# A change to a kernel

A Trainium2 kernel in raw Bass. Each change is traced through the code before it is run; then its result is given, and at the end why.

## The inputs

From the reference program:

~~~python
D_MODEL = 1024
BATCH = 1
SEQ = 256
DEPTH = 2
CHUNK = 64
N_A_LAYERS = DEPTH // 2
N_B_LAYERS = DEPTH - N_A_LAYERS
GMLP_BLOCK = 128
GMLP_WIDTH = D_MODEL
GMLP_GROUPS = 8
GMLP_GROUP_DIM = GMLP_WIDTH // GMLP_GROUPS
N_HEADS = 16
HEAD_DIM = D_MODEL // N_HEADS
LEFT_CHUNKS = 8
BAND = (LEFT_CHUNKS + 1) * CHUNK
PAD = LEFT_CHUNKS * CHUNK
REL_CLIP = 128
REL_SIZE = 2 * REL_CLIP + 1
D_FF = ((8 * D_MODEL // 3 + 127) // 128) * 128
CONV_WIDTH = 3
EPS = 1e-6
NEG_INF = -1e30
PLE_DIM = 256
SB_HEADS = 8
SB_HEAD_DIM = 64
SB_WIDTH = SB_HEADS * SB_HEAD_DIM
RW_HEADS = 8
RW_HEAD_DIM = 64
RW_WIDTH = RW_HEADS * RW_HEAD_DIM
RW_DECAY_LORA = 64
RW_AAA_LORA = 64
RW_GATE_LORA = 160
RW_GN_EPS = 64e-5
RW_IN = 3 * RW_WIDTH + RW_DECAY_LORA + RW_AAA_LORA + RW_GATE_LORA
HYB_IN = 3 * SB_WIDTH + RW_IN
HYB_OUT = SB_WIDTH + RW_WIDTH
MLA_HEADS = 16
MLA_NOPE = 64
MLA_ROPE = 32
MLA_V = 64
MLA_Q_RANK = 384
MLA_KV_RANK = 256
MLA_DOWN = MLA_Q_RANK + MLA_KV_RANK + MLA_ROPE
def setup_inputs(seed=0):
    out = dict(first_inputs(seed))
    for name, value in second_inputs(seed + 1).items():
        if name != "x":
            out[name + "_2"] = value
    return out
def setup_inputs(seed=0):
    import zlib
    import numpy as np
    out = dict(_drawn_inputs(seed))
    spreads = {}
    factors = {'a_v_norm_g': 5.007,
     'a_b_s': 7.592,
     'kv_norm_g': 8.0,
     'b_norm_g': 8.0,
     'f_conv_b': 5.26,
     'ffn_conv_b_2': 8.0,
     'ple_gate_norm_2': 5.866,
     'rw_a0_2': 4.227,
     'rw_k_k_2': 2.999,
     'rw_ln_w_2': 3.168,
     'rw_ln_b_2': 8.0,
     'mla_q_norm_2': 8.0,
     'mla_kv_norm_2': 5.198}
    for name, (base, spread) in spreads.items():
        noise = np.random.default_rng([zlib.crc32(name.encode()), seed]).standard_normal(out[name].shape)
        drawn = base * np.exp(spread * noise) if base else spread * noise
        out[name] = __import__('jax').numpy.asarray(drawn.astype(out[name].dtype))
    for name, factor in factors.items():
        out[name] = (out[name] * factor).astype(out[name].dtype)
    return out
~~~

## The kernel

This version passes the check below. Parts that the changes do not touch are left out, as marked.

~~~python
from contextlib import ExitStack
import numpy as np
import concourse.bass as bass
from concourse import mybir
F32 = mybir.dt.float32
F32R = mybir.dt.float32r
I32 = mybir.dt.int32
ALU = mybir.AluOpType
ACT = mybir.ActivationFunctionType
AX_X = mybir.AxisListType.X
P = 128
T = 256
D = 1024
KD = D // P
# ... lines 15 to 17 left out
CHUNK = 16 * P
RING = 4
AHEAD = 3
# ... lines 21 to 24 left out
HEADS = 16
SB_HEADS = 8
RBLK = 4
RCH = 64
NRCH = T // RCH
MLA_SCALE = 96 ** -0.5
# ... lines 31 to 36 left out
C0, NCH = {}, 0
for _name, _n in _PLAN:
    C0[_name] = NCH
# ... lines 40 to 48 left out
VC, NV = {}, 0
for _name, _n in _VECS:
    VC[_name] = NV
    NV += _n
# ... lines 53 to 58 stand in the diff
    with ExitStack() as ctx:
        def sem(name):
            return ctx.enter_context(nc.semaphore(name))
        def sb(name, shape, dt=F32, where=ctx):
            return where.enter_context(nc.sbuf_tensor(name, shape, dt))
        raw = [sb(f"raw{i}", [P, CHUNK]) for i in range(RING)]
        w_hi = [sb(f"w_hi{i}", [P, CHUNK], F32R) for i in range(RING)]
        w_lo = [sb(f"w_lo{i}", [P, CHUNK], F32R) for i in range(RING)]
        hT = sb("hT", [P, KD, T])
        vec = sb("vec", [P, NV])
        eye_ones = sb("eye_ones", [P, 2 * P])
# ... lines 70 to 72 left out
        xB = sb("xB", [P, KD, 2, T], F32R)
        with ExitStack() as ph:
            xt = sb("xt", [P, KD, T], where=ph)
            xA = sb("xA", [P, KD, 2, T], F32R, ph)
            with ExitStack() as f:
# ... lines 78 to 83 stand in the diff
                wsT = sb("wsT", [P, KD, P], where=f)
                bsb = sb("bsb", [P, KD, P], where=f)
                gm_junk = sb("gm_junk", [P, T], where=f)
                gm_sum = sb("gm_sum", [P, 8], where=f)
# ... lines 88 to 94 stand in the diff
                at_pt = [sb(f"at_pt{i}", [P, 384], where=f) for i in range(2)]
                at_st = sb("at_st", [P, 3, 2 * HEADS], where=f)
# ... lines 97 to 109 left out
            ml_bias, ml_fold = ml_con[:, 0:256], ml_con[:, 256:384]
# ... lines 111 to 122 stand in the diff
                w0b = sb("w0b", [P, 512], where=f)
                wlal = sb("wlal", [P, T], where=f)
                gl = sb("gl", [P, 2, T], where=f)
                pend = sb("pend", [P, RBLK, NRCH], where=f)
                om_mu = sb("om_mu", [P, 15], where=f)
# ... lines 128 to 134 stand in the diff
                    sb_lm = sb("sb_lm", [P, 2, 384], where=g)
                slot += [sb(f"slot{i}", [P, RBLK, T], where=f) for i in range(3, 12)]
# ... lines 137 to 142 left out
        ps = ctx.enter_context(nc.psum_tensor("ps", [P, 8, 512], F32))
        eye, ones = eye_ones[:, 0:P], eye_ones[:, P:2 * P]
        def half(bank, h):
            return ps[:, bank, T * h:T * h + T]
        def col(name, j=0, n=1):
            return vec[:, VC[name] + j:VC[name] + j + n]
# ... lines 149 to 156 left out
        raw_landed = [sem(f"raw_landed{i}") for i in range(RING)]
# ... lines 158 to 164 stand in the diff
        sq_made = sem("sq_made")
        ss_summed = sem("ss_summed")
# ... lines 167 to 179 left out
        hid_hi, hid_lo = sem("hid_hi"), sem("hid_lo")
# ... lines 181 to 192 stand in the diff
                             "sb_mixed", "sb_hi", "sb_lo")]
# ... lines 194 to 200 left out
            sem(n) for n in ("ch_x", "ch_xs", "ch_u", "ch_us", "ch_s", "ch_st", "ch_y")]
# ... lines 202 to 209 stand in the diff
        up_done, ml_evac, ml_rope, fold_done, kr_spread = [
# ... lines 211 to 225 left out
            def mark(self, ins):
                ins.then_inc(self.s, 1)
                self.n += 1
                return self.n
            def wait(self, n=None):
                self.eng.wait_ge(self.s, self.n if n is None else n)
        class Chunk:
            def __init__(self, first, it=None):
                self.first, self.it, self.slot = first, it, first % RING
            def count(self, more):
                return self.first + more if self.it is None else self.it * RING + (self.first + more)
            def landed(self):
                n = 16 * (self.first // RING + 1)
                return n if self.it is None else self.it * 16 + n
            def ahead(self):
                if self.it is None and self.first + AHEAD >= NCH:
                    return None
                return Chunk(self.first + AHEAD, self.it)
        ends_chunk = {7: C0["ml_q"] + 2, 11: C0["ml_k"], 15: C0["ml_k"] + 1, 19: C0["ml_v"]}
        def wait_up(eng, g):
            if g in ends_chunk:
                eng.wait_ge(chunk_used, ends_chunk[g] + 1)
            else:
# ... lines 249 to 255 stand in the diff
                    sp.wait_ge(lo_made, it * RING + (s + 1 - RING))
                    src = stream[bass.ds(it * RING + s, 1)].rearrange("a p n -> p (a n)")
                    sp.dma_start(raw[s][:], src).then_inc(raw_landed[s], 16)
            for c in range(NCH // RING * RING, NCH):
                sp.wait_ge(lo_made, c + 1 - RING)
                sp.dma_start(raw[c % RING][:], stream[c]).then_inc(raw_landed[c % RING], 16)
            for b in range(4):
                sp.wait_ge(xt_made, FINAL_XT + 2 * b + 2)
                sp.dma_start(out[:, 2 * b:2 * b + 2], xt[:, 2 * b:2 * b + 2]).then_inc(stored, 16)
            sp.wait_ge(stored, 64)
        @block.gpsimd
        def _(pool):
# ... lines 268 to 294 stand in the diff
            own = Own(act, act_own)
            def split_hi(c):
                if c is None:
                    return
# ... lines 299 to 323 stand in the diff
                def linear(acc, bank, q, off):
                    for b in range(2):
                        j = 2 * q + b if isinstance(q, int) else q * 2 + b
                        last = nc.scalar.activation(acc[:, b, :], half(bank, b), ACT.Identity,
                                                    bias=dcol(f"cb{f}", j, off),
# ... lines 329 to 361 left out
                d0 = C0[f"dn{f}"]
# ... lines 363 to 368 stand in the diff
                h0, m0 = HEADS * a, KD * a
                def exponent(h):
                    act.wait_ge(max_made, h0 + h + 1)
                    for t, (lo, hi) in enumerate(((0, P), (P, 384))):
                        last = nc.scalar.activation(pr[h % 3][:, lo:hi], pr[h % 3][:, lo:hi], ACT.Exp, scale=-1.0,
                                                    bias=st[:, 0, 2 * h + t:2 * h + t + 1],
                                                    accum_out=st[:, 1, 2 * h + t:2 * h + t + 1])
                    last.then_inc(exp_made, 1)
                def copy_turned(h):
                    act.wait_ge(prob_turned, h0 + h + 1)
                    if h >= 2:
                        act.wait_ge(mixed, h0 + h - 1)
                    nc.scalar.activation(pt[h % 2][:], ps[:, 2 + h % 2, 0:384], ACT.Copy).then_inc(turned_copied, 1)
                def round_o(m):
                    act.wait_ge(mixed, h0 + 2 * m + 2)
                    nc.scalar.activation(xB[:, m, 0, :], half(4 + m % 4, 0), ACT.Copy).then_inc(o_hi, 1)
                for i in range(HEADS + 4):
                    if i < HEADS:
                        exponent(i)
                    if 2 <= i <= HEADS + 1:
# ... lines 389 to 404 stand in the diff
                if g < 4:
                    dst = vnat[:, :, T * g:T * g + T]
                else:
                    dst = uT[:, 2 * (g - 4):2 * (g - 4) + 2, :]
                nc.scalar.activation(dst, ps[:, g % 4, :].rearrange("p (b t) -> p b t", b=2),
                                     ACT.Gelu_apprx_tanh).then_inc(gm_evac, 1)
                if g == 4:
                    act.wait_ge(gm_sums, 1)
# ... lines 413 to 420 stand in the diff
            round_x(OUT_KV, xB)
            round_x(OUT_Q, xA)
            for g in range(12):
                split_hi(Chunk(C0["at_k"] + g).ahead())
# ... lines 425 to 442 stand in the diff
            square_norm(N_HY)
            round_x(OUT_HY, xA)
            c0 = C0["hy"]
            def log_parts(u):
# ... lines 447 to 451 left out
                own.wait()
                own.mark(nc.scalar.activation(buf, buf, ACT.Exp, scale=-1.0))
                own.wait()
                nc.scalar.activation(buf, buf, ACT.Ln, bias=1.0).then_inc(stick_made, 1)
            def weights(u):
                act.wait_ge(arg_made, u + 1)
                nc.scalar.activation(sb_ls[u % 2][:], sb_ls[u % 2][:], ACT.Exp).then_inc(w_made, 1)
# ... lines 459 to 465 stand in the diff
                act.wait_ge(chunk_used, c0 + g + 1)
                two = ps[:, g % 3, :].rearrange("p (b t) -> p b t", b=2)
# ... lines 468 to 476 stand in the diff
# ... lines 477 to 533 left out
            for b in range(2):
                act.wait_ge(y_var, b + 1)
                own.mark(nc.scalar.activation(slot[14][:, 2 * b:2 * b + 2, :],
                                              ps[:, b, :].rearrange("p (b t) -> p b t", b=2), ACT.Ln,
                                              bias=col("gn_eps")))
                own.wait()
                nc.scalar.activation(slot[14][:, 2 * b:2 * b + 2, :], slot[14][:, 2 * b:2 * b + 2, :], ACT.Exp,
                                     scale=-0.5).then_inc(y_rstd, 1)
            for b in range(2):
# ... lines 543 to 557 stand in the diff
                for b in range(4):
                    if b < 3:
# ... lines 560 to 570 stand in the diff
                    split_hi(c.ahead())
# ... lines 572 to 578 stand in the diff
            round_x(OUT_ML, xA)
            act.wait_ge(cs_arg, 1)
            nc.scalar.activation(ml_cs[:], ml_ang, ACT.Sin).then_inc(cs_made, 1)
            c0 = C0["ml_d"]
# ... lines 583 to 600 left out
            for g in range(20):
# ... lines 602 to 605 left out
                if g < 8:
                    ins = nc.scalar.activation(ml_q[0:64, 2 * g:2 * g + 2, :], two[0:64], ACT.Copy, scale=-MLA_SCALE)
                elif g < 16:
                    ins = nc.scalar.activation(ml_k[0:64, 2 * (g - 8):2 * (g - 8) + 2, :], two[0:64], ACT.Copy)
                else:
                    t, n = divmod(g - 16, 2)
# ... lines 612 to 619 stand in the diff
            square_norm(N_FIN2)
        @block.vector
        def _(dve):
            own = Own(dve, dve_own)
            def link(ins):
                own.mark(ins)
                own.wait()
            def split_lo(c):
                if c is None:
                    return
                dve.wait_ge(hi_made, c.count(1))
                nc.vector.tensor_tensor(w_lo[c.slot][:], raw[c.slot][:], w_hi[c.slot][:].bitcast(F32),
                                        ALU.subtract).then_inc(lo_made, 1)
            def only_split(name, n):
                for j in range(n):
                    split_lo(Chunk(C0[name] + j).ahead())
# ... lines 636 to 642 left out
            def rest_x(o, dst, u):
                lo, hi = UNITS[u]
                dve.wait_ge(x_hi_made, 5 * o + u + 1)
# ... lines 646 to 658 stand in the diff
                                        ALU.add).then_inc(h_updated, 1)
            def add_projection(name):
                for g in range(4):
                    split_lo(Chunk(C0[name] + g).ahead())
                    dve.wait_ge(chunk_used, C0[name] + g + 1)
                    add_quarter(g, 4 + g)
            def ffn(f):
# ... lines 666 to 717 left out
                d0 = C0[f"dn{f}"]
# ... lines 719 to 724 stand in the diff
# ... lines 725 to 729 left out
            def attention(a, pr, st, bias):
                h0, m0 = HEADS * a, KD * a
                def biased_max(h):
                    dve.wait_ge(scored, h0 + h + 1)
                    if h >= 3:
                        dve.wait_ge(prob_turned, h0 + h - 2)
                    for t, (lo, hi) in enumerate(((0, P), (P, 384))):
                        last = nc.vector.tensor_tensor_reduce(
                            pr[h % 3][:, lo:hi], ps[:, h % 2, lo:hi], bias(h, t), 1.0, 3e38, ALU.add, ALU.min,
                            st[:, 0, 2 * h + t:2 * h + t + 1])
                    last.then_inc(max_made, 1)
                def normalise(h):
                    dve.wait_ge(exp_made, h0 + h + 1)
                    link(nc.vector.reciprocal(st[:, 2, 2 * h:2 * h + 2], st[:, 1, 2 * h:2 * h + 2]))
                    for t, (lo, hi) in enumerate(((0, P), (P, 384))):
                        last = nc.vector.tensor_scalar(pr[h % 3][:, lo:hi], pr[h % 3][:, lo:hi],
                                                       st[:, 2, 2 * h + t:2 * h + t + 1], None, ALU.mult)
                    last.then_inc(prob_made, 1)
                def rest_o(m):
                    dve.wait_ge(o_hi, m0 + m + 1)
                    nc.vector.tensor_tensor(xB[:, m, 1, :], half(4 + m % 4, 0), xB[:, m, 0, :].bitcast(F32),
                                            ALU.subtract).then_inc(o_lo, 1)
                for i in range(HEADS + 5):
                    if i < HEADS:
                        biased_max(i)
                    if 1 <= i <= HEADS:
# ... lines 756 to 767 stand in the diff
                    dve.wait_ge(gm_evac, g + 1)
                    for t in range(2):
# ... lines 770 to 772 left out
                        own.wait()
# ... lines 774 to 973 left out
            for b in range(2):
                dve.wait_ge(ro_hi, b + 1)
                nc.vector.tensor_tensor(xB[:, 4 + 2 * b:6 + 2 * b, 1, :], slot[15][:, 2 * b:2 * b + 2, :],
                                        xB[:, 4 + 2 * b:6 + 2 * b, 0, :].bitcast(F32), ALU.subtract).then_inc(ro_lo, 1)
            add_projection("hy_o")
            root(N_FF2)
            scale_x(OUT_FF2, xA, "ff_norm0")
            ffn(2)
# ... lines 982 to 990 stand in the diff
                dve.wait_ge(e_std, i + 1)
                link(nc.vector.reciprocal(pl_rs[:, 2:4], pl_rs[:, 0:2]))
                for t in range(2):
# ... lines 994 to 1004 stand in the diff
                    dve.wait_ge(g_on, 4 * i + g + 1)
                    link(nc.vector.tensor_tensor(pl_sg[g % 2][:], pl_sg[g % 2][:], pl_e[:, 2 * g:2 * g + 2, :], ALU.mult))
                    nc.vector.tensor_tensor(hT[:, 2 * g:2 * g + 2, :], hT[:, 2 * g:2 * g + 2, :], pl_sg[g % 2][:],
                                            ALU.add).then_inc(h_updated, 1)
# ... lines 1009 to 1071 left out
        def _(pe):
# ... lines 1073 to 1080 left out
            def plain(out, lhsT, rhs, start=True, stop=True):
# ... lines 1082 to 1100 stand in the diff
                            for b in range(2):
                                plain(half(bank, b), weight(c, 2 * k + b)[part], x[:, k, 0, :],
                                      k == 0 and b == 0 and part == 0, False)
                        ready(k, x_lo_made)
                        for b in range(2):
                            last = plain(half(bank, b), weight(c, 2 * k + b)[0], x[:, k, 1, :], False, k == KD - 1)
                        continue
                    for b in range(2):
                        last = three(half(bank, b), *weight(c, 2 * k + b), x[:, k, 0, :], x[:, k, 1, :],
                                     k == 0 and b == 0, k == KD - 1)
                last.then_inc(chunk_used, 1)
# ... lines 1112 to 1120 left out
            def x_ready(o):
                def ready(k, made):
                    for u, (lo, _) in enumerate(UNITS):
                        if lo == k:
                            pe.wait_ge(made, 5 * o + u + 1)
                return ready
            def ffn(f, n, o):
# ... lines 1128 to 1136 left out
                def down(d, c, start=False, stop=False):
                    pe.wait_ge(lo_made, c.count(1))
                    pe.wait_ge(hid_lo, d + (base + 1))
                    for b in range(KD):
                        for k in range(2):
# ... lines 1142 to 1145 left out
                            last = three(half(4 + b // 2, b % 2), *weight(c, KD * k + b), xh, xl,
# ... lines 1147 to 1154 stand in the diff
                with pe.Fori(0, (PAIRS - 3) // 2) as it:
# ... lines 1156 to 1159 left out
                with pe.Fori(0, 2) as it:
                    for s in range(RING):
# ... lines 1162 to 1167 stand in the diff
                    if h >= 2:
                        pe.wait_ge(max_made, h0 + h - 1)
                    plain(ps[:, h % 2, 0:P], q(h)[:, 0:P], k(h)[:, 0:P])
                    plain(ps[:, h % 2, P:384], q(h)[:, P:T], k(h)).then_inc(scored, 1)
# ... lines 1172 to 1178 left out
                def mix(h):
# ... lines 1180 to 1185 left out
                    plain(out[:, P:T], v[:, 1, 64 * h:64 * h + 64], pt[h % 2][:, T:384], start=False).then_inc(mixed, 1)
                for i in range(HEADS + 3):
                    if i < HEADS:
                        scores(i)
                    if 2 <= i <= HEADS + 1:
# ... lines 1191 to 1199 stand in the diff
                natural_chunk(Chunk(g), g, xA, x_ready(OUT_GM) if g == 0 else None)
# ... lines 1201 to 1205 left out
            for k in range(KD):
                for t in range(2):
                    last = plain(half(4 + k // 2, k % 2)[:, P * t:P * t + P], vnat[:, t, P * k:P * k + P], wsT[:, k, :])
# ... lines 1209 to 1217 stand in the diff
                x, o = (xB, OUT_KV) if g < 8 else (xA, OUT_Q)
# ... lines 1219 to 1237 stand in the diff
                for i in range(2):
                    bank = 4 + 2 * (u % 2) + i
# ... lines 1240 to 1378 left out
                    last.then_inc(g_proj, 1)
# ... lines 1380 to 1415 stand in the diff
# ... lines 1416 to 1459 left out
            pe.wait_ge(ml_rope, 8)
# ... lines 1461 to 1470 stand in the diff
def _chunks(blocks):
# ... lines 1472 to 1487 left out
    eye, ones = np.eye(P), np.ones((P, P))
    after = (i[:, None] > i[None, :])
# ... lines 1490 to 1498 left out
    hyc = np.concatenate([eye, ones, after, tri, head, head / 64.0, cum, cum_x] + small, 1)
# ... lines 1500 to 1531 left out
    stream = np.concatenate(parts, 0)
# ... lines 1533 to 1536 left out
    vecs = {
        "a_norm": a["a_norm_g"][0], "a_vnorm": a["a_v_norm_g"][0], "kv_norm": a["kv_norm_g"], "b_norm": a["b_norm_g"][0],
        "f_norm0": a["f_norm_g"][0], "f_norm1": a["f_norm_g"][1], "cw0": a["f_conv_w"][0], "cw1": a["f_conv_w"][1],
        "cb0": a["f_conv_b"][0], "cb1": a["f_conv_b"][1], "fin1": a["final_norm_g"],
        "at_norm0": a["attn_norm_2"][0], "at_norm1": a["attn_norm_2"][1], "ff_norm0": a["ffn_norm_2"][0],
        "ff_norm1": a["ffn_norm_2"][1], "cw2": a["ffn_conv_w_2"][0], "cw3": a["ffn_conv_w_2"][1],
# ... lines 1543 to 1551 left out
    hyc, mlc = _constants()
# ... lines 1553 to 1577 left out
~~~

## The check

Each version is built for the chip and then run in the instruction-level simulator with its race detector on. The run must end, and the outputs must be finite and agree with the reference within bounds. A version can fail by a data race, a semaphore race, a deadlock, NaN or inf, wrong values, a read of memory that it has not written, or a refusal by the build. The simulator fills memory that was never written with NaN and refuses most reads of bytes that still belong to an earlier tile.

## Change 1, to the kernel above

~~~diff
--- before.py
+++ after.py
@@ -53,6 +53,7 @@
 OUT_GM, OUT_GATED, OUT_FF0, OUT_KV, OUT_Q, OUT_FF1, OUT_HY, OUT_FF2, OUT_PL0, OUT_ML, OUT_FF3, OUT_PL1 = range(12)
 N_GM, N_FF0, N_AT, N_FF1, N_FIN1, N_HY, N_FF2, N_PL0, N_ML, N_FF3, N_PL1, N_FIN2 = range(12)
 FINAL_XT = 8 * 12
+GATE_BANK = (4, 6, 7, 5)
 UNITS = ((0, 1), (1, 2), (2, 4), (4, 6), (6, 8))
 EVACS = {4: 2, 8: 2, 14: 2, 16: 2}
 def build(nc, stream, x_t, vecs, wst, bsp, rel, hyc, w0, lora, mlc, pos, p_t, out):
@@ -78,6 +79,8 @@
                 hid = sb("hid", [P, KF, 2, T], F32R, f)
                 up_acc = [sb(f"up_acc{i}", [P, 2, T], where=f) for i in range(2)]
                 gate_acc = [sb(f"gate_acc{i}", [P, 2, T], where=f) for i in range(2)]
+                pl_in = sb("pl_in", [P, 2, T], where=f)
+                pl_x = sb("pl_x", [P, 2, 2, T], F32R, f)
             with ExitStack() as f:
                 uT = sb("uT", [P, KD, T], where=f)
                 vnat = sb("vnat", [P, 2, D], where=f)
@@ -88,7 +91,7 @@
                 gm_rs = sb("gm_rs", [P, 4], where=f)
             with ExitStack() as f:
                 at_qT = sb("at_qT", [P, KD, T], where=f)
-                at_k = sb("at_k", [P, HEADS, T], where=f)
+                at_k = sb("at_k", [P, KD, T], where=f)
                 at_v = sb("at_v", [P, 2, D], where=f)
                 at_bias = sb("at_bias", [P, HEADS, T], where=f)
                 at_pr = [sb(f"at_pr{i}", [P, 384], where=f) for i in range(3)]
@@ -111,12 +114,11 @@
             ml_diag = [t[:, 0:T].rearrange("p (a t) -> p a t", a=2) for t in ml_pt]
             ml_ang, ml_n = ml_pr[0][:, 0:T], ml_pr[1][:, 0:T]
             with ExitStack() as f:
-                pl_in = sb("pl_in", [P, 2, T], where=f)
-                pl_x = sb("pl_x", [P, 2, 2, T], F32R, f)
                 pl_e = sb("pl_e", [P, KD, T], where=f)
                 pl_sq = sb("pl_sq", [P, KD, T], where=f)
                 pl_rs = sb("pl_rs", [P, 4], where=f)
                 pl_diag = sb("pl_diag", [P, 2, P], where=f)
+                pl_rb = sb("pl_rb", [P, T], where=f)
                 pl_sg = [sb(f"pl_sg{i}", [P, 2, T], where=f) for i in range(2)]
             with ExitStack() as f:
                 hcon = sb("hcon", [P, HCON], where=f)
@@ -128,7 +130,7 @@
                 slot = [sb(f"slot{i}", [P, RBLK, T], where=f) for i in range(3)]
                 with ExitStack() as g:
                     sb_q = sb("sb_q", [P, RBLK, T], where=g)
-                    sb_k = sb("sb_k", [P, SB_HEADS, T], where=g)
+                    sb_k = sb("sb_k", [P, RBLK, T], where=g)
                     sb_v = sb("sb_v", [P, 2, 512], where=g)
                     sb_l = [sb(f"sb_l{i}", [P, 2, 384], where=g) for i in range(2)]
                     sb_ls = [sb(f"sb_ls{i}", [P, 2, 384], where=g) for i in range(2)]
@@ -158,7 +160,7 @@
         hi_made = sem("hi_made")
         lo_made = sem("lo_made")
         chunk_used = sem("chunk_used")
-        x_landed = sem("x_landed")
+        x_landed = [sem(f"x_landed{b}") for b in range(4)]
         vec_landed = sem("vec_landed")
         gm_landed = sem("gm_landed")
         h_updated = sem("h_updated")
@@ -181,12 +183,12 @@
         down_bank = sem("down_bank")
         gm_evac, gm_sums, gm_std, gm_scaled, gm_mixed, gm_masked = [
             sem(n) for n in ("gm_evac", "gm_sums", "gm_std", "gm_scaled", "gm_mixed", "gm_masked")]
-        qkv_evac, k_zeroed, bias_ready = sem("qkv_evac"), sem("k_zeroed"), sem("bias_ready")
+        qkv_evac, bias_ready = sem("qkv_evac"), sem("bias_ready")
         bias_landed, bias_negated = sem("bias_landed"), sem("bias_negated")
         scored, max_made, exp_made, prob_made, prob_turned, turned_copied, mixed = [
             sem(n) for n in ("scored", "max_made", "exp_made", "prob_made", "prob_turned", "turned_copied", "mixed")]
         o_hi, o_lo = sem("o_hi"), sem("o_lo")
-        hy_landed, lora_landed, sbk_zeroed = sem("hy_landed"), sem("lora_landed"), sem("sbk_zeroed")
+        hy_landed, lora_landed = sem("hy_landed"), sem("lora_landed")
         hy_evac, hy_lin, hy_mixed = sem("hy_evac"), sem("hy_lin"), sem("hy_mixed")
         z_made, log_made, stick_made, after_made, arg_made, w_made, w_masked, sb_mixed, sb_hi, sb_lo = [
             sem(n) for n in ("z_made", "log_made", "stick_made", "after_made", "arg_made", "w_made", "w_masked",
@@ -202,8 +204,8 @@
         y_made, y_mean, yc_made, y_sq, y_var, y_rstd, g_proj, ro_made, ro_hi, ro_lo = [
             sem(n) for n in ("y_made", "y_mean", "yc_made", "y_sq", "y_var", "y_rstd", "g_proj", "ro_made", "ro_hi",
                              "ro_lo")]
-        p_landed, p_hi, p_lo, e_done, e_evac, e_ss, e_std, e_rs, e_spread, g_on = [
-            sem(n) for n in ("p_landed", "p_hi", "p_lo", "e_done", "e_evac", "e_ss", "e_std", "e_rs", "e_spread", "g_on")]
+        p_landed, p_hi, p_lo, e_done, e_evac, e_ss, e_std, e_rs, e_spread, e_scaled, g_on = [
+            sem(n) for n in ("p_landed", "p_hi", "p_lo", "e_done", "e_evac", "e_ss", "e_std", "e_rs", "e_spread", "e_scaled", "g_on")]
         ml_landed, cs_arg, cs_made, c_evac, kr_made, c_ss, c_std, c_rs, c_spread, c_made, c_hi, c_lo = [
             sem(n) for n in ("ml_landed", "cs_arg", "cs_made", "c_evac", "kr_made", "c_ss", "c_std", "c_rs", "c_spread",
                              "c_made", "c_hi", "c_lo")]
@@ -249,7 +251,12 @@
                 eng.wait_ge(up_done, g + 1 - sum(e < g for e in ends_chunk))
         @block.sync
         def _(sp):
-            for c in range(RING):
+            sp.dma_start(raw[0][:], stream[0]).then_inc(raw_landed[0], 16)
+            sp.dma_start(eye_ones[:], hyc[:, 0:2 * P]).then_inc(vec_landed, 16)
+            for b in range(4):
+                sp.dma_start(hT[:, 2 * b:2 * b + 2], x_t[:, 2 * b:2 * b + 2]).then_inc(x_landed[b], 16)
+            sp.dma_start(vec[:], vecs).then_inc(vec_landed, 16)
+            for c in range(1, RING):
                 sp.dma_start(raw[c][:], stream[c]).then_inc(raw_landed[c], 16)
             with sp.Fori(1, NCH // RING) as it:
                 for s in range(RING):
@@ -268,27 +275,22 @@
             pool.wait_ge(gm_landed, 32)
             nc.gpsimd.memset(wsT[64:128, :, 0:64], 0.0).then_inc(gm_masked, 1)
             pool.wait_ge(h_updated, 8)
-            nc.gpsimd.memset(at_k[64:128, 0:HEADS:2, :], 0.0).then_inc(k_zeroed, 1)
-            nc.gpsimd.memset(at_k[0:64, 1:HEADS:2, :], 0.0).then_inc(k_zeroed, 1)
             pool.dma_start(at_bias[:], rel).then_inc(bias_landed, 16)
             pool.wait_ge(bias_landed, 16)
-            pool.wait_ge(k_zeroed, 2)
             nc.gpsimd.tensor_scalar(at_bias[:], at_bias[:], -1.0, None, ALU.mult).then_inc(bias_negated, 1)
             pool.wait_ge(bias_negated, 1)
             nc.gpsimd.memset(at_bias[0:64, :, 192:256], -NEG).then_inc(bias_ready, 1)
             pool.wait_ge(h_updated, 16)
             pool.dma_start(hcon[:], hyc[:, 2 * P:]).then_inc(hy_landed, 16)
             pool.dma_start(w0b[:], bass.AP(w0.tensor, 0, [[0, P], [1, 512]])).then_inc(hy_landed, 16)
-            nc.gpsimd.memset(sb_k[64:128, 0:SB_HEADS:2, :], 0.0).then_inc(sbk_zeroed, 1)
-            nc.gpsimd.memset(sb_k[0:64, 1:SB_HEADS:2, :], 0.0).then_inc(sbk_zeroed, 1)
             pool.wait_ge(x_lo_made, 5 * (OUT_HY + 1))
             pool.dma_start(lora_w[:], lora).then_inc(lora_landed, 16)
-            pool.wait_ge(h_updated, 28)
+            pool.wait_ge(h_updated, 24)
             pool.dma_start(pl_in[:], p_t[0]).then_inc(p_landed, 16)
             pool.wait_ge(h_updated, 32)
             pool.dma_start(ml_con[:], mlc).then_inc(ml_landed, 16)
             pool.dma_start(ml_pos[:], bass.AP(pos.tensor, 0, [[0, P], [1, T]])).then_inc(ml_landed, 16)
-            pool.wait_ge(h_updated, 40)
+            pool.wait_ge(h_updated, 36)
             pool.dma_start(pl_in[:], p_t[1]).then_inc(p_landed, 16)
         @block.scalar
         def _(act):
@@ -299,25 +301,36 @@
                 act.wait_ge(raw_landed[c.slot], c.landed())
                 at_least(act, chunk_used, c.count(1 - RING))
                 nc.scalar.activation(w_hi[c.slot][:], raw[c.slot][:], ACT.Copy).then_inc(hi_made, 1)
+            def square(n, b):
+                if n == 0:
+                    act.wait_ge(x_landed[b], 16)
+                else:
+                    act.wait_ge(h_updated, 4 * (n - 1) + b + 1)
+                nc.scalar.activation(xt[:, 2 * b:2 * b + 2, :], hT[:, 2 * b:2 * b + 2, :],
+                                     ACT.Square).then_inc(sq_made, 1)
             def square_norm(n):
                 for b in range(4):
-                    if n == 0:
-                        act.wait_ge(x_landed, 16)
-                    else:
-                        act.wait_ge(h_updated, 4 * (n - 1) + b + 1)
-                    nc.scalar.activation(xt[:, 2 * b:2 * b + 2, :], hT[:, 2 * b:2 * b + 2, :],
-                                         ACT.Square).then_inc(sq_made, 1)
+                    square(n, b)
+                root_norm(n)
+            def root_norm(n):
                 nc.scalar.preload_act_table(ACT.Sqrt)
                 act.wait_ge(ss_summed, n + 1)
                 nc.scalar.activation(std[:], ps[:, 4, 0:2], ACT.Sqrt, bias=col("eps"),
                                      scale=1.0 / D).then_inc(std_made, 1)
-            def round_x(o, dst):
-                for lo, hi in UNITS:
+            def round_x(o, dst, ahead=()):
+                for u, (lo, hi) in enumerate(UNITS):
                     act.wait_ge(xt_made, 8 * o + hi)
                     nc.scalar.activation(dst[:, lo:hi, 0, :], xt[:, lo:hi, :], ACT.Copy).then_inc(x_hi_made, 1)
-            def only_split(name, n, start=0):
-                for j in range(start, n):
-                    split_hi(Chunk(C0[name] + j).ahead())
+                    if u == 2:
+                        for c in ahead:
+                            split_hi(Chunk(c))
+            def split_and_square(name, n):
+                for g in range(4):
+                    split_hi(Chunk(C0[name] + g).ahead())
+                    if g:
+                        square(n, g - 1)
+                square(n, 3)
+                root_norm(n)
             def ffn(f):
                 c0, base, both = C0[f"up{f}"], PAIRS * f, f < 2
                 goff = KF if both else 0
@@ -363,6 +376,9 @@
                 with act.Fori(0, 2) as it:
                     for s in range(RING):
                         split_hi(Chunk(d0 + s, it).ahead())
+                if f >= 2:
+                    act.wait_ge(p_landed, 16 * (f - 1))
+                    nc.scalar.activation(pl_x[:, :, 0, :], pl_in[:], ACT.Copy).then_inc(p_hi, 1)
                 for s in range(8, PAIRS):
                     split_hi(Chunk(d0 + s).ahead())
             def attention(a, pr, pt, st):
@@ -389,16 +405,14 @@
                         copy_turned(i - 2)
                     if i >= 5 and i % 2:
                         round_o((i - 5) // 2)
-            act.dma_start(hT[:], x_t).then_inc(x_landed, 16)
-            act.dma_start(vec[:], vecs).then_inc(vec_landed, 16)
-            act.dma_start(eye_ones[:], hyc[:, 0:2 * P]).then_inc(vec_landed, 16)
+            split_hi(Chunk(0))
+            for b in range(4):
+                square(N_GM, b)
+            act.wait_ge(vec_landed, 32)
+            root_norm(N_GM)
             act.dma_start(wsT[:], wst).then_inc(gm_landed, 16)
             act.dma_start(bsb[:], bass.AP(bsp.tensor, 0, [[0, P], [P, KD], [1, P]])).then_inc(gm_landed, 16)
-            act.wait_ge(vec_landed, 32)
-            square_norm(N_GM)
-            for c in range(AHEAD):
-                split_hi(Chunk(c))
-            round_x(OUT_GM, xA)
+            round_x(OUT_GM, xA, ahead=range(1, AHEAD))
             for g in range(8):
                 split_hi(Chunk(g).ahead())
                 act.wait_ge(chunk_used, g + 1)
@@ -413,8 +427,7 @@
                     nc.scalar.activation(gm_rs[:, 0:2], gm_rs[:, 2:4], ACT.Sqrt, bias=col("eps"),
                                          scale=1.0 / D).then_inc(gm_std, 1)
             round_x(OUT_GATED, xB)
-            only_split("gm_o", 4)
-            square_norm(N_FF0)
+            split_and_square("gm_o", N_FF0)
             round_x(OUT_FF0, xA)
             ffn(0)
             square_norm(N_AT)
@@ -425,18 +438,14 @@
                 act.wait_ge(chunk_used, C0["at_k"] + g + 1)
                 two = ps[:, g % 4, :].rearrange("p (b t) -> p b t", b=2)
                 if g < 4:
-                    if g == 0:
-                        act.wait_ge(k_zeroed, 2)
-                    nc.scalar.activation(at_k[0:64, 4 * g:4 * g + 4:2, :], two[0:64], ACT.Copy)
-                    ins = nc.scalar.activation(at_k[64:128, 4 * g + 1:4 * g + 4:2, :], two[64:128], ACT.Copy)
+                    ins = nc.scalar.activation(at_k[:, 2 * g:2 * g + 2, :], two, ACT.Copy)
                 elif g < 8:
                     ins = nc.scalar.activation(at_v[:, :, T * (g - 4):T * (g - 3)], two, ACT.Copy)
                 else:
                     ins = nc.scalar.activation(at_qT[:, 2 * (g - 8):2 * (g - 8) + 2, :], two, ACT.Copy, scale=-0.125)
                 ins.then_inc(qkv_evac, 1)
             attention(0, at_pr, at_pt, at_st)
-            only_split("at_o", 4)
-            square_norm(N_FF1)
+            split_and_square("at_o", N_FF1)
             round_x(OUT_FF1, xA)
             ffn(1)
             square_norm(N_FIN1)
@@ -459,7 +468,6 @@
             def round_sb(u):
                 act.wait_ge(sb_mixed, u + 1)
                 nc.scalar.activation(xB[:, u, 0, :], half(3, u % 2), ACT.Copy).then_inc(sb_hi, 1)
-            act.wait_ge(sbk_zeroed, 2)
             act.wait_ge(mu_ready, 1)
             for g in range(14):
                 split_hi(Chunk(c0 + g).ahead())
@@ -468,9 +476,7 @@
                 if g < 2:
                     nc.scalar.activation(sb_q[:, 2 * g:2 * g + 2, :], two, ACT.Copy, scale=0.125).then_inc(hy_evac, 1)
                 elif g < 4:
-                    j = 4 * (g - 2)
-                    nc.scalar.activation(sb_k[0:64, j:j + 4:2, :], two[0:64], ACT.Copy)
-                    nc.scalar.activation(sb_k[64:128, j + 1:j + 4:2, :], two[64:128], ACT.Copy).then_inc(hy_evac, 1)
+                    nc.scalar.activation(sb_k[:, 2 * (g - 2):2 * (g - 2) + 2, :], two, ACT.Copy).then_inc(hy_evac, 1)
                 elif g < 6:
                     nc.scalar.activation(sb_v[:, :, T * (g - 4):T * (g - 3)], two, ACT.Copy).then_inc(hy_evac, 1)
                 else:
@@ -543,15 +549,12 @@
                 act.wait_ge(ro_made, b + 1)
                 nc.scalar.activation(xB[:, 4 + 2 * b:6 + 2 * b, 0, :], slot[15][:, 2 * b:2 * b + 2, :],
                                      ACT.Copy).then_inc(ro_hi, 1)
-            only_split("hy_o", 4)
-            square_norm(N_FF2)
+            split_and_square("hy_o", N_FF2)
             round_x(OUT_FF2, xA)
             ffn(2)
             def ple(i):
                 n, o = (N_PL0, OUT_PL0) if i == 0 else (N_PL1, OUT_PL1)
                 c0 = C0[f"pl_p{i}"]
-                act.wait_ge(p_landed, 16 * (i + 1))
-                nc.scalar.activation(pl_x[:, :, 0, :], pl_in[:], ACT.Copy).then_inc(p_hi, 1)
                 square_norm(n)
                 round_x(o, xA)
                 split_hi(Chunk(c0).ahead())
@@ -560,11 +563,10 @@
                         act.wait_ge(e_done, 3 * i + b + 1)
                     else:
                         act.wait_ge(chunk_used, c0 + 1)
-                    two = ps[:, b, :].rearrange("p (b t) -> p b t", b=2)
-                    nc.scalar.activation(pl_e[:, 2 * b:2 * b + 2, :], two, ACT.Copy)
-                    nc.scalar.activation(pl_sq[:, 2 * b:2 * b + 2, :], two, ACT.Square).then_inc(e_evac, 1)
+                    nc.scalar.activation(pl_sq[:, 2 * b:2 * b + 2, :], ps[:, b, :].rearrange("p (b t) -> p b t", b=2),
+                                         ACT.Square).then_inc(e_evac, 1)
                 act.wait_ge(e_ss, i + 1)
-                nc.scalar.activation(pl_rs[:, 0:2], ps[:, 6, 0:2], ACT.Sqrt, bias=col("eps"),
+                nc.scalar.activation(pl_rs[:, 0:2], ps[:, 5, T:T + 2], ACT.Sqrt, bias=col("eps"),
                                      scale=1.0 / D).then_inc(e_std, 1)
                 for g in range(4):
                     c = Chunk(c0 + 1 + g)
@@ -572,7 +574,7 @@
                     act.wait_ge(chunk_used, c.count(1))
                     if g >= 2:
                         act.wait_ge(h_updated, 4 * (n if i == 0 else n) + g - 1)
-                    nc.scalar.activation(pl_sg[g % 2][:], ps[:, g, :].rearrange("p (b t) -> p b t", b=2),
+                    nc.scalar.activation(pl_sg[g % 2][:], ps[:, GATE_BANK[g], :].rearrange("p (b t) -> p b t", b=2),
                                          ACT.Sigmoid).then_inc(g_on, 1)
             ple(0)
             square_norm(N_ML)
@@ -612,8 +614,7 @@
                     ins = nc.scalar.activation(ml_v[:, t, 512 * n:512 * n + 512], ps[:, g % 4, :], ACT.Copy)
                 ins.then_inc(ml_evac, 1)
             attention(1, ml_pr, ml_pt, ml_st)
-            only_split("ml_o", 4)
-            square_norm(N_FF3)
+            split_and_square("ml_o", N_FF3)
             round_x(OUT_FF3, xA)
             ffn(3)
             ple(1)
@@ -646,13 +647,15 @@
                 nc.vector.tensor_tensor(dst[:, lo:hi, 1, :], xt[:, lo:hi, :], dst[:, lo:hi, 0, :].bitcast(F32),
                                         ALU.subtract).then_inc(x_lo_made, 1)
             rest_after = {2: 0, 3: 1, 5: 2, 7: 3}
-            def scale_x(o, dst, gain):
+            def scale_x(o, dst, gain, ahead=()):
                 for k in range(KD):
                     nc.vector.scalar_tensor_tensor(out=xt[:, k, :], in0=hT[:, k, :], scalar=col(gain, k), in1=half(5, 0),
                                                    op0=ALU.mult, op1=ALU.mult).then_inc(xt_made, 1)
                     if k in rest_after:
                         rest_x(o, dst, rest_after[k])
                 rest_x(o, dst, 4)
+                for c in ahead:
+                    split_lo(Chunk(c))
             def add_quarter(b, bank):
                 nc.vector.tensor_tensor(hT[:, 2 * b:2 * b + 2, :], hT[:, 2 * b:2 * b + 2, :],
                                         ps[:, bank, :].rearrange("p (b t) -> p b t", b=2),
@@ -719,6 +722,10 @@
                 with dve.Fori(0, 2) as it:
                     for s in range(RING):
                         split_lo(Chunk(d0 + s, it).ahead())
+                if f >= 2:
+                    dve.wait_ge(p_hi, f - 1)
+                    nc.vector.tensor_tensor(pl_x[:, :, 1, :], pl_in[:], pl_x[:, :, 0, :].bitcast(F32),
+                                            ALU.subtract).then_inc(p_lo, 1)
                 for s in range(8, PAIRS):
                     split_lo(Chunk(d0 + s).ahead())
                 for b in range(4):
@@ -756,12 +763,10 @@
                         normalise(i - 1)
                     if i >= 6 and i % 2 == 0:
                         rest_o((i - 6) // 2)
+            split_lo(Chunk(0))
             dve.wait_ge(vec_landed, 32)
-            for c in range(AHEAD):
-                split_lo(Chunk(c))
-            dve.wait_ge(x_landed, 16)
             root(N_GM)
-            scale_x(OUT_GM, xA, "a_norm")
+            scale_x(OUT_GM, xA, "a_norm", ahead=range(1, AHEAD))
             for g in range(8):
                 split_lo(Chunk(g).ahead())
                 if g < 4:
@@ -982,9 +987,6 @@
             def ple(i):
                 n, o = (N_PL0, OUT_PL0) if i == 0 else (N_PL1, OUT_PL1)
                 c0 = C0[f"pl_p{i}"]
-                dve.wait_ge(p_hi, i + 1)
-                nc.vector.tensor_tensor(pl_x[:, :, 1, :], pl_in[:], pl_x[:, :, 0, :].bitcast(F32),
-                                        ALU.subtract).then_inc(p_lo, 1)
                 root(n)
                 scale_x(o, xA, f"pl_gnorm{i}")
                 split_lo(Chunk(c0).ahead())
@@ -994,11 +996,13 @@
                     last = nc.vector.tensor_scalar(pl_diag[:, t, :], eye, pl_rs[:, 2 + t:3 + t], None, ALU.mult)
                 last.then_inc(e_rs, 1)
                 dve.wait_ge(e_spread, i + 1)
+                link(nc.vector.tensor_copy(pl_rb[:], half(5, 1)))
                 for k in range(KD):
-                    own.mark(nc.vector.scalar_tensor_tensor(out=pl_e[:, k, :], in0=pl_e[:, k, :],
-                                                            scalar=col(f"pl_norm{i}", k), in1=half(7, 0), op0=ALU.mult,
-                                                            op1=ALU.mult))
-                own.wait()
+                    last = nc.vector.scalar_tensor_tensor(out=pl_e[:, k, :], in0=half(k // 2, k % 2),
+                                                          scalar=col(f"pl_norm{i}", k), in1=pl_rb[:], op0=ALU.mult,
+                                                          op1=ALU.mult)
+                last.then_inc(e_scaled, 1)
+                dve.wait_ge(e_scaled, i + 1)
                 for g in range(4):
                     c = Chunk(c0 + 1 + g)
                     split_lo(c.ahead())
@@ -1082,19 +1086,26 @@
                 return nc.tensor.matmul(out, lhsT, rhs, start=start, stop=stop, skip_group_check=True)
             def weight(c, i, n=1):
                 return w_hi[c.slot][:, P * i:P * (i + n)], w_lo[c.slot][:, P * i:P * (i + n)]
-            def sum_squares(n):
-                for b in range(4):
+            def sum_quarters(n, quarters):
+                for b in quarters:
                     pe.wait_ge(sq_made, 4 * n + b + 1)
                     for k in (2 * b, 2 * b + 1):
                         for t in range(2):
                             last = plain(ps[:, 4, t:t + 1], xt[:, k, P * t:P * t + P], ones[:, 0:1], k == 0 and t == 0,
                                          k == KD - 1)
-                last.then_inc(ss_summed, 1)
+                if b == 3:
+                    last.then_inc(ss_summed, 1)
+            def sum_squares(n, done=0):
+                sum_quarters(n, range(done, 4))
+                spread(n)
+            def spread(n):
                 pe.wait_ge(rs_made, n + 1)
                 plain(half(5, 0), ones, rs_diag[:].rearrange("p a t -> p (a t)")).then_inc(rs_spread, 1)
-            def wide_chunk(c, bank, x, ready=None):
+            def wide_chunk(c, bank, x, ready=None, between={}):
                 pe.wait_ge(lo_made, c.count(1))
                 for k in range(KD):
+                    if k in between:
+                        between[k]()
                     if ready is not None:
                         ready(k, x_hi_made)
                         for part in range(2):
@@ -1147,8 +1158,10 @@
                                          start and k == 0 and b % 2 == 0, stop and k == 1)
                         if stop and b % 2 and b < KD - 1:
                             last.then_inc(down_bank, 1)
+                        if stop and b == 5:
+                            sum_quarters(n + 1, (0,))
                     last.then_inc(chunk_used, 1)
-                sum_squares(n)
+                sum_squares(n, 3)
                 pair(0, 0, Chunk(c0), Chunk(c0 + 1), x_ready(o), True)
                 pair(1, 1, Chunk(c0 + 2), Chunk(c0 + 3), None, True)
                 pair(2, 0, Chunk(c0 + 4), Chunk(c0 + 5))
@@ -1162,6 +1175,7 @@
                         down(it * RING + (1 + s), Chunk(d0 + 1 + s, it))
                 down(9, Chunk(d0 + 9))
                 down(10, Chunk(d0 + 10), stop=True)
+                sum_quarters(n + 1, (1,))
             def attention(a, q, k, v, pr, pt):
                 h0, m0 = HEADS * a, KD * a
                 def scores(h):
@@ -1191,9 +1205,10 @@
                         turn(i - 2)
                     if i >= 3:
                         mix(i - 3)
-            def project(name, x, ready):
+            def project(name, x, ready, n):
                 for g in range(4):
-                    wide_chunk(Chunk(C0[name] + g), 4 + g, x, ready if g == 0 else None)
+                    early = {4: lambda: sum_quarters(n, (0, 1)), 7: lambda: sum_quarters(n, (2,))} if g == 3 else {}
+                    wide_chunk(Chunk(C0[name] + g), 4 + g, x, ready if g == 0 else None, early)
             pe.wait_ge(vec_landed, 32)
             sum_squares(N_GM)
             for g in range(4):
@@ -1209,9 +1224,9 @@
                 if k % 2:
                     last.then_inc(gm_mixed, 1)
             pe.wait_ge(xt_made, 8 * OUT_GATED + 2)
-            project("gm_o", xB, x_ready(OUT_GATED))
+            project("gm_o", xB, x_ready(OUT_GATED), N_FF0)
             ffn(0, N_FF0, OUT_FF0)
-            sum_squares(N_AT)
+            sum_squares(N_AT, 2)
             for g in range(12):
                 if g >= 4:
                     pe.wait_ge(qkv_evac, g - 3)
@@ -1219,19 +1234,21 @@
                 (natural_chunk if 4 <= g < 8 else wide_chunk)(Chunk(C0["at_k"] + g), g % 4, x,
                                                               x_ready(o) if g in (0, 8) else None)
             pe.wait_ge(qkv_evac, 12)
-            attention(0, lambda h: at_qT[:, h // 2, :], lambda h: at_k[:, h, :], at_v, at_pr, at_pt)
+            attention(0, lambda h: at_qT[64 * (h % 2):64 * (h % 2) + 64, h // 2, :],
+                      lambda h: at_k[64 * (h % 2):64 * (h % 2) + 64, h // 2, :], at_v, at_pr, at_pt)
             pe.wait_ge(o_lo, 8)
-            project("at_o", xB, None)
+            project("at_o", xB, None, N_FF1)
             ffn(1, N_FF1, OUT_FF1)
-            sum_squares(N_FIN1)
+            sum_squares(N_FIN1, 2)
             sum_squares(N_HY)
             def stick_scores(u):
                 if u >= 2:
                     pe.wait_ge(arg_made, u - 1)
                 for i in range(2):
-                    h, bank = 2 * u + i, 4 + 2 * (u % 2) + i
-                    plain(ps[:, bank, 0:T], sb_k[:, h, 0:P], sb_q[:, u, :])
-                    last = plain(ps[:, bank, T:384], sb_k[:, h, P:T], sb_q[:, u, P:T])
+                    bank = 4 + 2 * (u % 2) + i
+                    r = slice(64 * i, 64 * i + 64)
+                    plain(ps[:, bank, 0:T], sb_k[r, u, 0:P], sb_q[r, u, :])
+                    last = plain(ps[:, bank, T:384], sb_k[r, u, P:T], sb_q[r, u, P:T])
                 last.then_inc(z_made, 1)
             def stick_after(u):
                 pe.wait_ge(log_made, u + 1)
@@ -1380,36 +1397,42 @@
             head_sums(6, 12, h_mean, y_mean, lambda b: pe.wait_ge(y_made, b // 2 + 1) if b % 2 == 0 else None)
             head_sums(0, 13, h_mean, y_var, lambda b: pe.wait_ge(y_sq, b // 2 + 1) if b % 2 == 0 else None)
             pe.wait_ge(ro_lo, 2)
-            project("hy_o", xB, None)
+            project("hy_o", xB, None, N_FF2)
             ffn(2, N_FF2, OUT_FF2)
             def ple(i):
                 n, o = (N_PL0, OUT_PL0) if i == 0 else (N_PL1, OUT_PL1)
                 c = Chunk(C0[f"pl_p{i}"])
-                sum_squares(n)
                 pe.wait_ge(p_lo, i + 1)
                 pe.wait_ge(lo_made, c.count(1))
                 for b in range(KD):
+                    if b == 4:
+                        sum_quarters(n, (2, 3))
                     for k in range(2):
                         last = three(half(b // 2, b % 2), *weight(c, KD * k + b), pl_x[:, k, 0, :], pl_x[:, k, 1, :],
                                      k == 0, k == 1)
                     if b % 2 and b < KD - 1:
                         last.then_inc(e_done, 1)
                 last.then_inc(chunk_used, 1)
+                spread(n)
                 for g in range(4):
-                    pe.wait_ge(e_evac, 4 * i + g + 1)
-                    wide_chunk(Chunk(C0[f"pl_g{i}"] + g), g, xA, x_ready(o) if g == 0 else None)
+                    if g == 3:
+                        pe.wait_ge(e_scaled, i + 1)
+                    early = {}
+                    if g == 3:
+                        early = {4: lambda: sum_quarters(n + 1, (0, 1)), 7: lambda: sum_quarters(n + 1, (2,))}
+                    wide_chunk(Chunk(C0[f"pl_g{i}"] + g), GATE_BANK[g], xA, x_ready(o) if g == 0 else None, early)
                     if g == 0:
                         pe.wait_ge(e_evac, 4 * i + 4)
                         for k in range(KD):
                             for t in range(2):
-                                last = plain(ps[:, 6, t:t + 1], pl_sq[:, k, P * t:P * t + P], ones[:, 0:1],
+                                last = plain(ps[:, 5, T + t:T + t + 1], pl_sq[:, k, P * t:P * t + P], ones[:, 0:1],
                                              k == 0 and t == 0, k == KD - 1)
                         last.then_inc(e_ss, 1)
                     elif g == 1:
                         pe.wait_ge(e_rs, i + 1)
-                        plain(half(7, 0), ones, pl_diag[:].rearrange("p a t -> p (a t)")).then_inc(e_spread, 1)
+                        plain(half(5, 1), ones, pl_diag[:].rearrange("p a t -> p (a t)")).then_inc(e_spread, 1)
             ple(0)
-            sum_squares(N_ML)
+            sum_squares(N_ML, 3)
             for g in range(3):
                 wide_chunk(Chunk(C0["ml_d"] + g), g, xA, x_ready(OUT_ML) if g == 0 else None)
             for j, ks in enumerate(((0, 1, 2), (3, 4))):
@@ -1461,10 +1484,10 @@
             pe.wait_ge(kr_spread, 2)
             attention(1, lambda h: ml_q[:, h, :], lambda h: ml_k[:, h, :], ml_v, ml_pr, ml_pt)
             pe.wait_ge(o_lo, 16)
-            project("ml_o", xB, None)
+            project("ml_o", xB, None, N_FF3)
             ffn(3, N_FF3, OUT_FF3)
             ple(1)
-            sum_squares(N_FIN2)
+            sum_squares(N_FIN2, 3)
 def _cols(v):
     v = np.asarray(v).reshape(-1)
     return v.reshape(-1, P).T
~~~

### Trace

1. Hunks in order.
- `GATE_BANK = (4, 6, 7, 5)`; `pl_in`, `pl_x` move into the FFN scope; `at_k`, `sb_k` shrink to two heads per block; `pl_rb` is new.
- `x_landed` becomes four semaphores; `k_zeroed`, `sbk_zeroed` and their memsets go; `e_scaled` is new.
- Start-up loads move to SP; `pl_in` loads wait for `h_updated` 24 and 36.
- ACT: `square`, `root_norm`, `split_and_square`, `round_x(ahead)`; `pl_x` high split moves into `ffn`; full-partition K copies; `ple` reads bank 5 and `GATE_BANK`.
- DVE: `scale_x(ahead)`; `pl_x` low split moves into `ffn`; `pl_e` is made from banks 0 to 3 and `pl_rb`.
- PE: `sum_quarters` into `ps[:, 4, 0:2]` is issued early in `project`, `down`, `ple`; score matmuls use 64-row slices; the `e_evac` wait per gate chunk goes.

2. `h_updated` counts. `square(n, b)` waits for `4*(n-1)+b+1`. So gm_o gives 1–4, ffn0 5–8, at_o 9–12, ffn1 13–16, final norm 17–20, hy_o 21–24, ffn2 25–28, ple0 29–32, ml_o 33–36, ffn3 37–40. This agrees with the old constants 28 and 40 before each `ple`.

3. Start-up. Can `ahead` deadlock? ACT issues `split_hi(1), split_hi(2)` after unit 2 of `round_x`, needing only `raw_landed`. DVE runs `split_lo(1), split_lo(2)` after `rest_x(o, dst, 4)`. PE's chunk 0 needs `lo_made >= 1`, given by the first `split_lo(Chunk(0))`. The counts of `hi_made` stay in order 0, 1, 2, 3. `vec_landed` takes two DMAs and every waiter asks for the full 32. DVE loses its `x_landed` wait; its read of `hT` follows `root`, whose body is left out, and that follows all four squares through `ss_summed`. No cycle appears.

4. `pl_in` in the FFN scope. It now aliases the hybrid and MLA scopes. `h_updated >= 24` follows all of hy_o, 36 all of ml_o, so those phases are finished. Its last reader in ffn2 is DVE before `h_updated` 28, long before `ml_con` loads at 32. Does `pl_x` overlap `pl_e`/`pl_sq`, which start at the same base? `pl_x` lies after `hid` (KF × 2 × 256 × 4 B = 45056 B for KF = 22); the ple scope holds 8192 + 8192 + about 1056 + 1024 + 4096 B, below that. They are disjoint.

5. Early sums in `project`, g = 3. The chunk writes bank 7; `sum_quarters(n, (0, 1))` writes bank 4. `sq_made >= 4n+1` follows ACT's wait on `h_updated` for quarter 0, which is DVE's `add_quarter(0, 4)`, the last reader of bank 4. ACT's `square(n, 0)` comes after `split_hi(ahead of g=1)`, which needs `chunk_used` only up to chunk g = 0. Quarter 2 needs `chunk_used` of g = 2, already marked. The `start=True` clears bank 4 only, so the group in bank 7 is untouched. Quarter 3 follows in `sum_squares(n, 3)` with no start between. This closes.

6. Early sums in `down`, last chunk. At b = 5 the down writes to bank 4 (b = 0, 1) are over. Quarter 0 waits for `sq_made`, hence `h_updated`, hence `down_bank` from b = 1. ACT's last `split_hi` needs `chunk_used` of chunk d0+9 only. The DVE lines that wait on `down_bank` are left out. The stream of sums 0, 1, then (2, 3) is complete for N_AT, N_FIN1 and both `ple`.

7. `ple` on PE. The projection into banks 0 to 3 now precedes the sums. It waits for `p_lo`, issued by DVE after the two `Fori` trips of the down phase, so after the pair-phase work on those banks; the ACT side of that phase is left out. `half(5, 1)` and `ps[:, 5, T:T+2]` are written after gate chunk 0, whose `x_ready` needs `x_lo_made` unit 4, after every DVE read of `half(5, 0)`. ACT's Sqrt, the spread, and the DVE copy are chained by `e_ss`, `e_std`, `e_rs`, `e_spread`. Gate 3 writes bank 5 after `pe.wait_ge(e_scaled, i + 1)`. Gate 0 writes bank 4 after `spread(n)`, which follows ACT's read through `rs_made`. The early sum into bank 4 follows `h_updated`, hence `g_on` for gate 0. The new DVE op has one PSUM input, `in0`, with `pl_rb` in SBUF, which is legal. ACT's reads of banks 0 to 3 precede DVE's through `e_evac` and `e_ss`.

8. Does ACT reach `square(n+1, 0)` while PE stands inside gate 3? ACT's loop at g = 3 runs `act.wait_ge(chunk_used, c.count(1))` with `c = Chunk(c0 + 1 + 3)`, the mark of gate chunk 3 itself. `square_norm(N_ML)` comes only after `ple(0)` returns. On PE, gate chunk 3 calls `between[4]()`, which is `sum_quarters(n + 1, (0, 1))`, and that runs `pe.wait_ge(sq_made, 4 * (n+1) + 1)` before `last.then_inc(chunk_used, 1)` at the end of the chunk. With n = N_PL0 = 7: PE needs `sq_made >= 33`; ACT has made 4 × 8 = 32 squares for norms 0 to 7. The 33rd is `square(8, 0)`, behind the wait for gate 3's `chunk_used`. The diff gives ACT's `ple` loop no `square` call; the printed lines show `split_hi(c.ahead())`, the wait, the `g >= 2` wait and the Sigmoid. PE waits on ACT and ACT waits on PE, on every schedule. Step 7's remark on the early sum into bank 4 therefore concerns an instruction that never issues.

9. Earlier candidates: 64-row score matmuls. In `scores(h)` head h uses rows `64*(h%2)` and bank `h % 2`, so the two row tiles go to different banks; both matmuls of one head share a row tile. The Trainium skill, page "PSUM — Partial Sum Buffer", states that different row tiles must not access one bank at once. Neighbours on PE are `turn` (banks 2, 3) and `mix` (banks 4 to 7). Bank 0 is reused by h+2 on the same rows behind `max_made`. In `stick_scores`, i = 0 and 1 use banks 4 and 5 (or 6 and 7), again one bank per row tile. The neighbouring `stick_after` body is left out. Both operands start at the same partition, 0 or 64.

10. Removed zeroing. `at_k[:, 2g:2g+2]` for g = 0 to 3 fills all 8 blocks; `sb_k` for g = 2, 3 fills all 4. The lost `k_zeroed` wait carried `h_updated >= 8`; the K copy still follows `square_norm(N_AT)`, which waits for 8. The `sbk_zeroed` wait carried 16, and `square_norm(N_HY)` waits for 20.

11. Weighing. Steps 3 to 7, 9 and 10 show no certain fault before the first `ple`; an aliasing or row-tile report in left-out lines remains possible but unshown. The cycle of step 8 is certain: PE stops at k = 4 of gate chunk 3 in `ple(0)`. The run is forecast to deadlock there.

Verdict before the run: it deadlocks (chance of passing: 3 in 100).

### Result

The version deadlocked.

~~~text
DeadlockException: Deadlock detected!
simulate(): machine quiescent with 52 timeline(s) still parked — deadlock:
  core 0 I-11641: parked on SemWait { wait: SyncWait { sync_type: semaphore, id: 114, ant_name: Some("sq_made"), wait_mode: sem_ge_imm, wait_value: Some(33), wait_reg: None }, receive_overhead_ns: 29 }
  core 0 I-136: parked on SemWait { wait: SyncWait { sync_type: semaphore, id: 113, ant_name: Some("h_updated"), wait_mode: sem_ge_imm, wait_value: Some(32), wait_reg: None }, receive_overhead_ns: 8 }
  core 0 I-13925: parked on SemWait { wait: SyncWait { sync_type: semaphore, id: 105, ant_name: Some("lo_made"), wait_mode: sem_ge_reg, wait_value: None, wait_reg: Some("SP_tmp_77") }, receive_overhead_ns: 0 }
[cut]
~~~

## Trying a fix

Step 8 of the trace found it: `I-11641` is parked on `sq_made` 33, the first square of `N_ML`. The cut message's `h_updated` 32 is the matching unfinished last quarter. ACT must square quarters 0 to 2 before waiting for gate 3, in both `ple` calls.

~~~diff
--- before.py
+++ after.py
@@ -572,4 +572,6 @@
                     c = Chunk(c0 + 1 + g)
                     split_hi(c.ahead())
+                    if g:
+                        square(n + 1, g - 1)
                     act.wait_ge(chunk_used, c.count(1))
                     if g >= 2:
@@ -578,5 +580,6 @@
                                          ACT.Sigmoid).then_inc(g_on, 1)
             ple(0)
-            square_norm(N_ML)
+            square(N_ML, 3)
+            root_norm(N_ML)
             round_x(OUT_ML, xA)
             act.wait_ge(cs_arg, 1)
@@ -619,5 +622,6 @@
             ffn(3)
             ple(1)
-            square_norm(N_FIN2)
+            square(N_FIN2, 3)
+            root_norm(N_FIN2)
         @block.vector
         def _(dve):
~~~

At g = 3 ACT now has quarter 2 squared after `h_updated` 4n+3, which needs only gates 0 to 2, so PE can finish gate 3. Each norm still gets four squares in order. `xt` is overwritten only after DVE's updates, behind all `rest_x` reads. The remaining risk is a race or a wrong value after `ple(0)` that the deadlock hid, likely in left-out lines. Chance of passing: 84 in 100.

The patched version passed the check.

The run confirms that the first deadlock is gone and that no second fault appears; the patched version was not run on a chip. The cycle is cured with more order than needed: `square(n + 1, g - 1)` makes the Sigmoid of gates 1 and 2 wait for DVE's preceding quarter, so ACT no longer fills one `pl_sg` buffer while DVE reads the other. "ACT must square" holds only while PE's early sums stay inside gate 3.

## Why change 1 failed

The rule that decides the case: a wait inside a block must not depend on the increment that ends that block. Here `last.then_inc(chunk_used, 1)` ends gate chunk 3 and ACT's next norm follows it. Before the change PE's whole `sum_squares(N_ML)` came after all four gate chunks, so the same ACT order was harmless.

A chip would hang too (not run): the waits cannot be met on any schedule, the first of the three hang causes listed at the opening of the Trainium skill, "Debugging Trainium Hangs".

The trace in hindsight. Step 8 decided it. Step 7's "The projection into banks 0 to 3 now precedes the sums" is false: quarters 0 and 1 are summed earlier, in `ffn`, and `sum_quarters(n, (2, 3))` runs at `b == 4`, before the matmuls into banks 2 and 3. No fault comes of it: those sums write bank 4, and ACT's `square_norm(n)` in `ple` stands before its waits on this projection's `e_done` and `chunk_used`. Step 4 took KF = 22, whose definition is left out; `D_FF` = 2816 = 22 × 128 agrees with it. Steps 3, 6, 7 and 9 rested partly on left-out lines (`root`, the `down_bank` waits, ACT's pair phase, `stick_after`). The patched version keeps all those lines and passes, which settles the aliasing and row-tile doubts for the simulator only. The trace named no second fault, and the run shows none.

To carry over. When a consumer's wait is moved earlier, into the middle of a block that ends by incrementing a semaphore, find the producer of the awaited count in its engine's program order and check that it does not stand, directly or through another engine, behind a wait on that same increment. Repeat the check at every call site of the early wait: here the early sums of `project` and of `ple` get their squares from different ACT loops.
